# A change to a kernel

A Trainium2 kernel in Tile. Each change is traced through the code before it is run; then its result is given, and at the end why.

## The inputs

From the reference program:

~~~python
D_MODEL = 1024
BATCH = 1
SEQ = 256
DEPTH = 1
MEM_LEN = 256
DA_HEADS = 4
DA_HEAD_DIM = 64
DA_V_DIM = 2 * DA_HEAD_DIM
DA_QK_WIDTH = DA_HEADS * 2 * DA_HEAD_DIM
DA_WIDTH = DA_HEADS * DA_V_DIM
RW_HEADS = 4
RW_HEAD_DIM = 64
RW_WIDTH = RW_HEADS * RW_HEAD_DIM
RW_DECAY_LORA = 64
RW_AAA_LORA = 64
RW_GATE_LORA = 128
RW_COLS = 3 * RW_WIDTH + RW_DECAY_LORA + RW_AAA_LORA + RW_GATE_LORA
MEM_HEADS = 4
MEM_HEAD_DIM = 64
MEM_WIDTH = MEM_HEADS * MEM_HEAD_DIM
D_MIX = DA_WIDTH + RW_WIDTH + MEM_WIDTH
D_IN = 2 * DA_QK_WIDTH + DA_WIDTH + RW_COLS + MEM_WIDTH
Q_BLOCK = 128
N_GROUPS = 4
EXPERTS_PER_GROUP = 4
N_EXPERTS = N_GROUPS * EXPERTS_PER_GROUP
TOP_K_IN_GROUP = 2
D_EXPERT = 512
RMS_EPS = 1e-6
RW_GN_EPS = 64e-5
MASK_VALUE = -1e30
MIX = D_MODEL // 2
GM_CHUNK = 128
GM_GROUPS = 4
GM_GW = MIX // GM_GROUPS
CONV_WIDTH = 4
LRU_BLOCKS = 8
LRU_BW = MIX // LRU_BLOCKS
LRU_C = 8.0
N_HEADS = 8
HEAD_DIM = MIX // N_HEADS
N_KV = 2
HPG = N_HEADS // N_KV
CMP_LEN = 32
def setup_inputs(seed=0):
    out = dict(first_inputs(seed))
    for name, value in second_inputs(seed + 1).items():
        if name != "x":
            out[name + "_2"] = value
    return out
def setup_inputs(seed=0):
    import zlib
    import numpy as np
    out = dict(_drawn_inputs(seed))
    spreads = {}
    factors = {'da_lambda_q2': 2.914,
     'da_lambda_k2': 7.18,
     'rw_w2': 8.0,
     'rw_k_k': 24.27,
     'rw_k_a': 4.349,
     'rw_gn_w': 4.135,
     'rw_gn_b': 7.123,
     'mem_norm': 7.55,
     'mem_q_norm': 6.344,
     'mem_k_norm': 8.0,
     'b_group_router': 22.56,
     'b_expert_router': 5.154,
     'norm1_g_2': 3.232,
     'gm_norm_g_2': 8.0,
     'gm_b_2': 8.0,
     'lru_ba_2': 64.0,
     'lru_bx_2': 22.217,
     'cmp_pe_2': 64.0,
     'pool_scale_2': 5.785,
     'norm2_g_2': 4.63,
     'router_b_group_2': 8.0,
     'router_b_expert_2': 19.993,
     'final_norm_g_2': 8.471,
     'da_q_norm': 8.0,
     'da_k_norm': 2.892,
     'da_lambda_q1': 8.0,
     'da_lambda_k1': 8.0,
     'ffn_norm': 4.58,
     'conv_b_2': 7.07}
    for name, (base, spread) in spreads.items():
        noise = np.random.default_rng([zlib.crc32(name.encode()), seed]).standard_normal(out[name].shape)
        drawn = base * np.exp(spread * noise) if base else spread * noise
        out[name] = jnp.asarray(drawn.astype(out[name].dtype))
    for name, factor in factors.items():
        out[name] = (out[name] * factor).astype(out[name].dtype)
    return out
~~~

## The kernel

This version passes the check below. Parts that the changes do not touch are left out, as marked.

~~~python
import math
from contextlib import ExitStack
import concourse.bass as bass
import concourse.tile as tile
from concourse import mybir
from concourse.bass import ds
from concourse._compat import with_exitstack
import concourse._compat as _compat
def _warn_once_fixed(msg, *args, **kwargs):
    kwargs.pop("level", None)
    pass
_compat.warn_once_per_call_stack = _warn_once_fixed
# ... lines 13 to 21 left out
I32 = mybir.dt.int32
AF = mybir.ActivationFunctionType
OP = mybir.AluOpType
# ... lines 25 to 37 left out
SV_N = _c
# ... lines 39 to 43 left out
SV2_N = _c
# ... lines 45 to 49 left out
CC_N = _c
# ... lines 51 to 55 left out
C1_N = _c
# ... lines 57 to 61 left out
C2_N = _c
# ... lines 63 to 94 left out
class Build:
    def __init__(self, ctx, tc, A, out, taps=None, stop=None):
        self.ctx, self.tc, self.nc, self.A, self.out = ctx, tc, tc.nc, A, out
# ... lines 98 to 110 left out
    def al(self, *shape, top=False, tag=None):
        n = 1
        for k in shape:
            n *= k
        small = n <= 64
        m = -(-n // 16) * 16 if small else -(-n // 256) * 256
        spans = [(a, b) for a, b in self.free if b - a >= m and (b <= SMALL) == small]
        assert spans, (f"no room for {m * 4} bytes a partition; free {[(a, b - a) for a, b in self.free]}; "
                       f"live {sorted((a, m, t) for a, m, _, t in self.own.values())}")
        if top:
            a, b = spans[-1]
        else:
            a, b = min(spans, key=lambda x: (x[1] - x[0], x[0]))
        at = b - m if top else a
        self.free.remove((a, b))
        if at > a:
            self.free.append((a, at))
        if at + m < b:
            self.free.append((at + m, b))
        self.free.sort()
        v = self.view(self.arena[:, at:at + n], shape)
        self.own[id(v)] = (at, m, v, tag or sys._getframe(1).f_code.co_name + str(sys._getframe(1).f_lineno))
        self.used += m
        self.peak = max(self.peak, self.used)
        return v
    def fr(self, *views):
        for v in views:
            at, m = self.own.pop(id(v))[:2]
            self.used -= m
            self.free.append((at, at + m))
        self.free.sort()
        out = []
        for a, b in self.free:
            if out and out[-1][1] == a and a != SMALL:
                out[-1] = (out[-1][0], b)
            else:
                out.append((a, b))
        self.free = out
    def ps(self, name, tag):
        return self.psum.tile([128, 512], F32, name=name, tag=tag, bufs={"pj": 3, "rw": 3, "at": 2}[tag])
# ... lines 151 to 157 left out
    def mm3(self, out, l, r, start=True, stop=True):
        self.mm(out, l[0], r[0], start=start, stop=False)
        self.mm(out, l[0], r[1], start=False, stop=False)
        self.mm(out, l[1], r[0], start=False, stop=stop)
    def tr(self, out, in_):
        self.clock += 110
        self.nc.tensor.transpose(out, in_, self.C("ident")[:in_.shape[0], :in_.shape[0]])
    def C(self, n):
        for names, t in ((CC, self.cst), (C1, self.cst1), (C2, self.cst2)):
            if n in names:
                return t[:, names[n][0]:names[n][1]]
# ... lines 169 to 172 left out
    def weave(self, *streams):
        live = [[g, 0.0] for g in streams]
        while live:
            ok = [x for x in live if x[1] <= self.clock]
            if not ok:
                self.clock = min(x[1] for x in live)
                continue
            for x in ok:
                try:
                    lat = next(x[0])
                except StopIteration:
                    live.remove(x)
                    break
                if lat is None:
                    x[1] = self.clock + 50
                    continue
                x[1] = self.clock + lat
                break
    def wait(self, *flags):
        while not all(f in self.flags for f in flags):
            yield None
    def rsqrt(self, x, out=None):
        v = self.nc.vector
        n = x.shape[1]
        i, t, xh = self.al(n), self.al(n), self.al(n)
        y = out if out is not None else self.al(n)
        ii = i.bitcast(I32)
        v.tensor_scalar(ii, x.bitcast(I32), 1, None, op0=OP.arith_shift_right)
        v.tensor_scalar(y.bitcast(I32), ii, -1.0, float(0x5F3759DF), op0=OP.mult, op1=OP.add)
        v.tensor_scalar(xh, x, -0.5, None, op0=OP.mult)
        for _ in range(3):
            v.tensor_tensor(t, y, y, op=OP.mult)
            v.tensor_tensor(t, t, xh, op=OP.mult)
            v.scalar_tensor_tensor(y, t, 1.5, y, op0=OP.add, op1=OP.mult)
        self.fr(i, t, xh)
        return y
    def split(self, src, hi, lo, lo_engine=None):
# ... lines 210 to 226 stand in the diff
    def chunk(self, i):
        assert i in self.chunks, (i, self.at)
        return self.chunks[i]
    def bulk(self, subs, ahead=3):
        done = []
        def prep(s):
            i, pick, last, use = s
            n = self.wi % 4
            self.wi += 1
            src = pick(self.chunk(i))
            sh = src.shape[1:]
            w = self.wb[n]
            k = 1
            for x in sh:
                k *= x
            hi, lo = self.view(w[:, 0:k], sh), self.view(w[:, 512:512 + k], sh)
            self.split(src, hi, lo)
            if last:
                self.drop(i)
            return hi, lo
        for n, s in enumerate(subs):
            while len(done) < min(n + ahead, len(subs)):
                done.append(prep(subs[len(done)]))
            s[3](*done[n])
            yield 0
    def run(self):
        ctx, tc, nc, A = self.ctx, self.tc, self.nc, self.A
        pool = ctx.enter_context(tc.tile_pool(name="sb", bufs=1))
        self.psum = ctx.enter_context(tc.tile_pool(name="psum", bufs=1, space=bass.MemoryType.PSUM))
# ... lines 256 to 258 left out
        ar = pool.tile([128, ARENA_R], F32R, name="arena_r")
        self.RA, self.RB, self.RW = ar[:, 0:4096], ar[:, 4096:8192], ar[:, 8192:12288]
# ... lines 261 to 273 stand in the diff
        self.moe(1)
        self.tap("x2", self.x)
        if self.stop == "moe1":
            return
        self.ring_max = 10
        self.phase2()
        self.tap("x3", self.x)
        self.ring_max = 11
        self.moe(2)
        self.final()
    def plan(self):
        A = self.A
# ... lines 286 to 339 stand in the diff
        self.mT = (self.view(self.RB[:, 0:2048], (8, 256)), self.view(self.RB[:, 2048:4096], (8, 256)))
        sq = self.al(8, 256)
        for j in range(4):
            s.activation(sq[:, 2 * j:2 * j + 2], xT[:, 2 * j:2 * j + 2], AF.Square)
# ... lines 344 to 355 left out
        cb, sh = self.al(8, 257), self.al(8, 256)
        g.memset(cb[:, :, 0:1], 0.0)
        def shift(j):
# ... lines 359 to 362 left out
            for i in (2 * j, 2 * j + 1):
                v.scalar_tensor_tensor(sh[:, i], sh[:, i], self.V("mu", i), cb[:, i, 1:257], op0=OP.mult, op1=OP.add)
        self.weave(self.bulk([u for j, i in enumerate(self.W["rw"]) for u in self.fm_subs(i, hT, lambda j=j: shift(j))]))
        pt = self.ps("pts", "rw")
        self.sum_features(pt, sq)
        self.rs_x, self.em_x = self.token_stats(pt)
# ... lines 369 to 376 stand in the diff
        for c in range(2):
            for h in range(2):
                def use(hi, lo, c=c, h=h):
                    if c == 0 and h == 0:
                        self.fm_ps = self.ps("pp", "pj")
                    o = self.fm_ps[:, 256 * c:256 * c + 256]
                    for kk in range(4):
                        k = 4 * h + kk
                        self.mm3(o, (hi[:, kk], lo[:, kk]), (src[0][:, k], src[1][:, k]), start=k == 0, stop=k == 7)
                    if c == 1 and h == 1:
                        evac()
                subs.append((i, lambda w, c=c, h=h: w[:, 4 * h:4 * h + 4, 128 * c:128 * c + 128], c == 1 and h == 1, use))
        return subs
    def tm_subs(self, ids, src, evac, n=512, nk=8):
# ... lines 391 to 393 left out
        subs = []
        for j in range(steps):
            i = ids[j * len(ids) // steps]
            jj = j % (steps // len(ids))
            def use(hi, lo, j=j):
                if j == 0:
                    st["ps"] = [self.ps("pq", "pj") for _ in range(2)]
                for kk in range(per):
                    k = per * j + kk
                    for t in range(2):
                        sl = slice(128 * t, 128 * t + 128)
                        self.mm3(st["ps"][t][:, :n], (src[0][:, k, sl], src[1][:, k, sl]), (hi[:, kk], lo[:, kk]),
                                 start=k == 0, stop=k == nk - 1)
                if j == steps - 1:
                    for t in range(2):
                        evac(t, st["ps"][t])
# ... lines 410 to 417 left out
    def token_stats(self, pt, parts=1):
# ... lines 419 to 424 left out
        rs = self.rsqrt(ms)
        self.fr(ms)
        return rs, em
    def bulk1(self):
# ... lines 429 to 452 left out
        def scaled(dst, rs, flag, c0=0, c1=512):
# ... lines 454 to 458 left out
        def later(subs, n=2):
            i, pick, last, use = subs[n]
# ... lines 461 to 464 left out
            return subs
        hT, W = self.hT, self.W
        self.qT = self.al(4, 256)
        yield from self.bulk(self.tm_subs(W["qda"], hT, normed(self.qT, self.g8[:, 0:1], self.em_x, 8, "q")))
        self.kT = self.al(4, 256)
# ... lines 470 to 477 stand in the diff
            g.tensor_tensor(sqm, mT_f[:, 4 * h:4 * h + 4], mT_f[:, 4 * h:4 * h + 4], op=OP.mult)
            yield 3000
# ... lines 480 to 491 left out
            ev_v(t, pq)
        yield from self.bulk(later(self.tm_subs(W["memkv"], self.mT, ev)))
# ... lines 494 to 517 stand in the diff
                v.scalar_tensor_tensor(self.x[:, t, c], po[t][h], scale, self.x[:, t, c], op0=OP.mult, op1=OP.add)
    def heads64(self, pq, n, em):
        v, s = self.nc.vector, self.nc.scalar
        q3 = pq.rearrange("p (h e) -> p h e", e=64)
        sq, ss, qn = self.al(n, 64), self.al(n), self.al(n, 64)
        s.activation(sq, q3, AF.Square)
        v.tensor_reduce(ss, sq, axis=AX.X, op=OP.add)
        v.tensor_scalar(ss, ss, 1.0 / 64, em, op0=OP.mult, op1=OP.add)
        rs = self.rsqrt(ss)
# ... lines 527 to 529 left out
    def rwkv(self, sh):
        nc = self.nc
        v, s, g = nc.vector, nc.scalar, nc.gpsimd
        V, C, mm, al, fr = self.V, self.C, self.mm, self.al, self.fr
        r, k, vv, xwa, xg = sh[:, 0:2], sh[:, 2:4], sh[:, 4:6], sh[:, 6], sh[:, 7]
        T = lambda: al(2, 256)
# ... lines 536 to 542 left out
        s.activation(sg, xg, AF.Tanh, scale=0.5)
        v.tensor_scalar(sg, sg, 0.5, 0.5, op0=OP.mult, op1=OP.add)
        yield 1500
        pw = self.ps("pw", "rw").rearrange("p (c t) -> p c t", c=2)
# ... lines 547 to 554 left out
        s.activation(dec, dec, AF.Exp, scale=cdec, bias=cb_)
# ... lines 556 to 576 left out
        sk, AL, RH, be, ka, bh, kh = T(), T(), T(), T(), T(), T(), T()
# ... lines 578 to 581 left out
        g.tensor_tensor(be, kr, a, op=OP.mult)
        v.tensor_tensor(be, be, rA, op=OP.mult)
# ... lines 584 to 601 left out
        for lhs, dst, scaled in ((be, (LT, Mb), True), (ka, (Lk, Mk), False)):
            for h in range(2):
                pg = self.ps("pg", "rw").rearrange("p (q u t) -> p q u t", q=2, u=4)
# ... lines 605 to 622 left out
        for n, src in enumerate((AL, bh, kh, vv)):
# ... lines 624 to 638 left out
        u8 = lambda name: self.ps(name, "rw").rearrange("p (u t) -> p u t", u=8)
# ... lines 640 to 725 left out
        py = u8("py")
# ... lines 727 to 746 left out
        rs = self.rsqrt(var)
# ... lines 748 to 750 left out
        rk, bo, yt = T(), T(), T()
        g.tensor_tensor(rk, r, km, op=OP.mult)
# ... lines 753 to 761 left out
        pt = self.ps("pyt", "rw").rearrange("p (c t i) -> p c t i", c=2, t=2)
# ... lines 763 to 765 left out
        for c in range(2):
            s.activation(yt[:, c], pt[:, c].rearrange("p t i -> p (t i)"), AF.Identity, scale=V("gn_w", c), bias=V("gn_b", c))
        v.tensor_tensor(yt, yt, bo, op=OP.add)
        v.tensor_tensor(self.mix[:, 4:6], pgt, yt, op=OP.mult)
        fr(rk, bo, yt, Yn, km, sg, sh)
        self.tap("o_rw", self.mix[:, 4:6])
# ... lines 772 to 778 stand in the diff
        lp, nlam = al(2), al(1)
        v.tensor_tensor(lp[:, 0:1], V("lq1"), V("lk1"), op=OP.mult)
        v.tensor_tensor(lp[:, 1:2], V("lq2"), V("lk2"), op=OP.mult)
        yield from self.wait("v")
        qT, kT, va = self.qT, self.kT, self.va
        pl = self.ps("pl", "at")
        mm(pl[:, 0:2], self.ones, lp)
# ... lines 786 to 797 stand in the diff
            sc = al(2, 384)
            for m in range(2):
                hm = slice(64 * m, 64 * m + 64)
# ... lines 801 to 838 left out
        for b in range(2):
            po = self.ps("pda", "at")
# ... lines 841 to 847 left out
            sq, ss, on = al(4, 128), al(4), al(4, 128)
# ... lines 849 to 852 left out
            rs = self.rsqrt(ss)
# ... lines 854 to 866 left out
    def memattn(self):
        nc = self.nc
        v, s, g = nc.vector, nc.scalar, nc.gpsimd
        mm, al, fr = self.mm, self.al, self.fr
        yield from self.wait("km", "mv", "qm")
# ... lines 872 to 896 left out
        def out(c):
            po = self.ps("pmo", "at")
# ... lines 899 to 922 left out
        out(1)
# ... lines 924 to 942 stand in the diff
        first = self.C("first")[:, None, :].to_broadcast([128, 2, 4])
        bc = lambda m: m[:, :, None].to_broadcast([128, 2, 4])
        def top(x, m, oh):
            v.tensor_reduce(m, x, axis=AX.X, op=OP.max)
            v.tensor_tensor(oh, x, bc(m), op=OP.is_equal)
# ... lines 948 to 967 left out
        d, w1, w2 = al(2), al(2), al(2)
        v.tensor_tensor(d, m2, m1, op=OP.subtract)
        s.activation(d, d, AF.Exp)
        v.scalar_tensor_tensor(w1, d, 1.0, p, op0=OP.add, op1=OP.mult)
        v.reciprocal(w1, w1)
        v.tensor_tensor(w2, w1, d, op=OP.mult)
        gate, mask = al(2, 16), al(2, 16)
        v.tensor_tensor(ge, o1, bc(w1), op=OP.mult)
        v.tensor_tensor(e2, o2, bc(w2), op=OP.mult)
        v.tensor_tensor(ge, ge, e2, op=OP.add)
        v.tensor_tensor(o1, o1, o2, op=OP.add)
        for dst, x in ((gate, ge), (mask, o1)):
            v.tensor_tensor(dst.rearrange("p t (g e) -> p t g e", g=4), gob,
                            x[:, :, None, :].to_broadcast([128, 2, 4, 4]), op=OP.mult)
        fr(gm, go, m1, o1, m2, o2, ge, p, em, el, e2, d, w1, w2)
        return gate, mask
    def moe(self, li):
        tc, nc, A = self.tc, self.nc, self.A
# ... lines 986 to 1018 stand in the diff
        mm(pr[:, 16:32], C("ustrict"), mask[:, 1], start=False, stop=True)
        mm(pr[:, 32:48], C("ones"), mask[:, 0], start=True, stop=False)
        mm(pr[:, 32:48], C("ones"), mask[:, 1], start=False, stop=True)
        rk, cnt = al(2, 16), al(1)
        v.scalar_tensor_tensor(rk, pr[:, 0:32].rearrange("p (t e) -> p t e", t=2), 1.0, mask, op0=OP.add, op1=OP.mult)
        v.tensor_reduce(cnt, pr[:, 32:48], axis=AX.X, op=OP.max)
        cnti = al(1).bitcast(I32)
# ... lines 1026 to 1034 stand in the diff
        xe = {}
        for p in range(8):
            if p % 2 == 0:
                xe[p // 2] = al(8, 256)
                oq = [OH[:, t, 2 * p:2 * p + 4].rearrange("p e s -> p (e s)") for t in range(2)]
                for k2 in range(4):
                    pg = self.ps("pga", "at").rearrange("p (k s) -> p k s", k=2)
                    for k in range(2):
                        c = 256 * k2 + 128 * k
# ... lines 1044 to 1050 stand in the diff
            pgu = []
            for m in range(2):
                po = self.ps("pgu", "pj")
                pgu.append(po)
# ... lines 1055 to 1078 left out
            hT = al(4, 128)
# ... lines 1080 to 1099 left out
            for t in range(2):
                for hf in range(2):
                    c = slice(512 * hf, 512 * hf + 512)
                    po = self.ps("psx", "rw")
                    mm(po, OHT[:, p, 128 * t:128 * t + 128], yh[:, c], start=True, stop=False)
                    mm(po, OHT[:, p, 128 * t:128 * t + 128], yl[:, c], start=False, stop=True)
# ... lines 1106 to 1114 stand in the diff
        src = self.A[f"moe{li}"]
        most = nc.values_load(cnti[0:1, 0:1], min_val=0, max_val=256,
                              skip_runtime_bounds_check_because="a count of 256 tokens")
        xT, w, hT = al(8, 256), al(2048), al(4, 256)
        th, hh = al(512), al(512)
        g2, g3 = al(2, 16), al(2, 16)
        with tc.If(most > 64):
            for t in range(2):
                for h in range(2):
                    c = slice(512 * h, 512 * h + 512)
                    v.tensor_tensor(th, xh[:, t, c].bitcast(F32), xl[:, t, c].bitcast(F32), op=OP.add)
# ... lines 1126 to 1132 stand in the diff
                for ab in range(2):
                    def load(j):
                        nc.sync.dma_start(w, src[ds(i + (j + ab), 1)].rearrange("a p f -> (a p) f"))
                    pgu = [[self.ps("pgd", tag) for _ in range(2)] for tag in ("pj", "rw")]
# ... lines 1137 to 1160 left out
                    for t in range(2):
                        for hf in range(2):
                            c = slice(512 * hf, 512 * hf + 512)
                            v.tensor_tensor(self.x[:, t, c], py[t][hf], self.x[:, t, c], op=OP.add)
                v.tensor_copy(g3, g2)
                v.tensor_copy(g2[:, :, 0:14], g3[:, :, 2:16])
# ... lines 1167 to 1175 stand in the diff
    def gelu2(self, x, out):
        v, s = self.nc.vector, self.nc.scalar
# ... lines 1178 to 1181 left out
        s.activation(q, q, AF.Tanh, scale=math.sqrt(2.0 / math.pi))
        v.scalar_tensor_tensor(out, q, 1.0, x, op0=OP.add, op1=OP.mult)
        self.fr(q)
    def phase2(self):
# ... lines 1186 to 1197 stand in the diff
            pt = self.ps("pht2", "at").rearrange("p (k t) -> p k t", k=2)
            for k in range(2):
                for t in range(2):
                    c = 256 * k2 + 128 * k
                    self.tr(pt[:, k, 128 * t:128 * t + 128], xs[:, t, c:c + 128])
            for k in range(2):
                kk = 2 * k2 + k
# ... lines 1205 to 1212 left out
    def bulk2(self):
        nc, A = self.nc, self.A
        v, s, g = nc.vector, nc.scalar, nc.gpsimd
        al, fr, hT, W = self.al, self.fr, self.hT, self.W
# ... lines 1217 to 1224 left out
        def kv(j):
            if j == 0:
                s.copy(self.kc_f, tw())
            else:
                s.copy(self.KA, tw()[:, :, 0:128])
                s.copy(self.KB, tw()[:, :, 128:256])
# ... lines 1231 to 1238 stand in the diff
        pg = self.ps("png", "at")
        self.gt = al(2, 24)
        for t in range(2):
            for k in range(8):
                self.mm(pg[:, 24 * t:24 * t + 24], hf[:, k, 128 * t:128 * t + 128], wg[:, k], start=k == 0, stop=k == 7)
# ... lines 1244 to 1249 left out
        yield from fm("rec2", lambda j: s.copy(self.rc[:, 2 * j:2 * j + 2, 3:259], tw()), "rec")
        self.u2, self.g2_ = al(4, 256), al(4, 256)
# ... lines 1252 to 1258 stand in the diff
            self.gelu2(p, y)
            q, ss = al(512), al(1)
            s.activation(q, y, AF.Square, accum_out=ss)
            v.tensor_scalar(ss, ss, 1.0 / 512, 4e-6, op0=OP.mult, op1=OP.add)
            r = self.rsqrt(ss)
# ... lines 1264 to 1269 left out
        self.xd = al(4, 272)
        g.memset(self.xd[:, :, 0:16], 0.0)
        yield from fm("xd2", lambda j: s.copy(self.xd[:, 2 * j:2 * j + 2, 16:272], tw()), "xd")
        ma = al(8, 256)
        order = (0, 3, 1, 2)
        for m, n in enumerate(order):
            yield from self.wait(f"y{n}")
            y = self.ysT.pop(n)
            rb = self.view(self.RB[:, 2048 * (m % 2):2048 * (m % 2) + 2048], (2, 4, 256))
# ... lines 1279 to 1282 left out
            for d in range(4):
# ... lines 1284 to 1287 left out
                subs = self.fm_subs(W["mg2"][4 * m + d], hT, gate_)
                for c in range(2):
                    def use(hi, lo, c=c):
                        if c == 0:
                            st["p"] = self.ps("pbr", "pj").rearrange("p (c t) -> p c t", c=2)
                        for k in range(4):
                            self.mm3(st["p"][:, c], (hi[:, k], lo[:, k]), (yp[0][:, k], yp[1][:, k]), start=k == 0, stop=k == 3)
                        if c == 1:
                            t = st["t"]
                            o = ma[:, 2 * d:2 * d + 2]
                            if m == 0:
                                v.scalar_tensor_tensor(o, t, 1.0, st["p"], op0=OP.add, op1=OP.mult)
                            else:
                                v.scalar_tensor_tensor(t, t, 1.0, st["p"], op0=OP.add, op1=OP.mult)
                                g.tensor_tensor(o, o, t, op=OP.add)
                            fr(t)
# ... lines 1304 to 1322 stand in the diff
            for c2 in range(2):
                for n in range(2):
                    gi = 2 * c + c2
                    self.mm(pm[:, c2, n], self.vn[:, n, 128 * gi:128 * gi + 128], ws[:, gi])
# ... lines 1327 to 1336 left out
    def rglru(self):
        nc, A = self.nc, self.A
        v, s, g = nc.vector, nc.scalar, nc.gpsimd
        V, al, fr = self.V, self.al, self.fr
# ... lines 1341 to 1344 left out
        s.activation(e, z, AF.Exp, scale=-1.0)
# ... lines 1346 to 1355 left out
        v.scalar_tensor_tensor(a4, a4, 2.0, z, op0=OP.mult, op1=OP.add)
        v.tensor_scalar(a4, a4, 4.0, None, op0=OP.mult)
# ... lines 1358 to 1365 stand in the diff
            v.tensor_scalar(xc[:, c], rc[:, c, 0:256], V("conv_w", c), V("conv_b", c), op0=OP.mult, op1=OP.add)
            for k in range(1, 4):
# ... lines 1368 to 1372 left out
        for n, dst in enumerate((ra, ri)):
# ... lines 1374 to 1384 left out
        s.activation(sq, ra, AF.Tanh, scale=0.5)
        s.activation(ra, ra, AF.Exp, scale=-1.0)
# ... lines 1387 to 1396 left out
        yield from self.wait("gate")
# ... lines 1398 to 1402 left out
    def pool(self):
        nc, A = self.nc, self.A
# ... lines 1405 to 1412 stand in the diff
        prev, cur = xd, pa
        for i, w in enumerate((2, 4, 8, 16)):
            d = w // 2
            lo = w - 1
            g.tensor_tensor(cur[:, i:4, lo:272], prev[:, i:4, lo:272], prev[:, i:4, lo - d:272 - d], op=OP.add)
            sums.append(cur[:, i, 16:272])
            prev, cur = cur, (pb if cur is pa else pa)
        po = al(4, 256)
# ... lines 1421 to 1439 left out
    def nsa(self):
        nc, A = self.nc, self.A
        v, s, g = nc.vector, nc.scalar, nc.gpsimd
# ... lines 1443 to 1454 stand in the diff
            src = self.kc_f[:, c]
            blk = bass.AP(tensor=src.tensor, offset=src.offset, ap=[list(src.ap[0]), [1, 32], [16, 15]])
            g.tensor_tensor(kb, blk, pe[:, c, :, None].to_broadcast([128, 32, 15]), op=OP.add)
# ... lines 1458 to 1467 left out
        s.activation(q, q, AF.Tanh, scale=math.sqrt(2.0 / math.pi))
# ... lines 1469 to 1490 left out
        yield from self.wait("v")
# ... lines 1492 to 1494 left out
        for j in range(4):
# ... lines 1496 to 1544 left out
            po = self.ps("pno", "rw")
# ... lines 1546 to 1561 left out
def pack(i):
# ... lines 1563 to 1565 left out
    c_ = np.ascontiguousarray
# ... lines 1567 to 1569 left out
    def tmc(w):
        d, f = w.shape
        k = 2048 // f
        return c_(w.reshape(d // (128 * k), k, 128, f).transpose(0, 2, 1, 3))
    o["x"] = c_(a["x"][0])
    o["xT"] = c_(a["x"][0].T.reshape(8, 128, 256).transpose(1, 0, 2))
    o["memT"] = c_(a["mem"][0].T.reshape(8, 128, 256).transpose(1, 0, 2))
    o["pos"] = c_(a["positions"])
    w = a["w_in"][0]
    o["w_rw"] = fmc(w[:, 1536:2560])
    for n, c in (("w_qda", 0), ("w_kda", 512), ("w_vda", 1024)):
# ... lines 1581 to 1587 stand in the diff
        sv = np.zeros((128, n), np.float32)
        for key, x in src.items():
            x = np.asarray(x).reshape(-1)
# ... lines 1591 to 1596 left out
    src = {n: a[s][0] for n, s in (("attn_norm", "attn_norm"), ("mem_norm", "mem_norm"), ("mu", "rw_mu"), ("w0", "rw_w0"),
# ... lines 1598 to 1605 left out
    def experts(wg, wu, wd):
        out = np.empty((8, 3, 2, 2, 128, 2048), np.float32)
        for m, w in enumerate((wg, wu)):
            out[:, m] = w.reshape(8, 2, 2, 4, 128, 512).transpose(0, 2, 1, 4, 3, 5).reshape(8, 2, 2, 128, 2048)
        out[:, 2] = wd.reshape(8, 2, 2, 2, 128, 1024).transpose(0, 2, 1, 4, 3, 5).reshape(8, 2, 2, 128, 2048)
        return out.reshape(96, 128, 2048)
    o["moe1"] = experts(a["w_e_gate"][0], a["w_e_up"][0], a["w_e_down"][0])
    o["moe2"] = experts(a["moe_w_gate_2"][0], a["moe_w_up_2"][0], a["moe_w_down_2"][0])
    for n, gw, ew, gbias, ebias, fg in ((1, "w_group_router", "w_expert_router", "b_group_router", "b_expert_router", "ffn_norm"),
                                        (2, "router_w_group_2", "router_w_expert_2", "router_b_group_2", "router_b_expert_2", "norm2_g_2")):
# ... lines 1616 to 1622 stand in the diff
    o["w2_q"] = fmc(heads)
    kv = w[:, 2560:3328]
    o["w2_kv"] = fmc(np.concatenate([kv[:, 0:256], kv[:, 256:384], kv[:, 512:640]], 1))
    o["w2_tk"] = tmc(np.concatenate([kv[:, 384:512], kv[:, 640:768]], 1))
# ... lines 1627 to 1633 left out
    br = a["w_branch_2"][0].copy()
    br[2] = br[2].reshape(2, 4, 64, 1024).transpose(1, 0, 2, 3).reshape(512, 1024)
# ... lines 1636 to 1658 left out
def kernel(**inputs):
# ... lines 1660 to 1671 left out
    for i, (shape, dtype) in enumerate(_OUTS):
        dt = _mybir.dt.from_np(_np.dtype(dtype))
        outs.append(nc.dram_tensor(f"out_{i}_dram", shape, dt, kind="ExternalOutput").ap())
# ... lines 1675 to 1678 left out
~~~

## The check

Each version is built for the chip and then run in the instruction-level simulator with its race detector on. The run must end, and the outputs must be finite and agree with the reference within bounds. A version can fail by a data race, a semaphore race, a deadlock, NaN or inf, wrong values, a read of memory that it has not written, or a refusal by the build. The simulator fills memory that was never written with NaN and refuses most reads of bytes that still belong to an earlier tile. Tile gives a tile its slot at its first write; tiles of one tag take their slots in the order in which the code first writes them, while other ready work may be reordered; a deadlock over slots is found when the kernel is built. The race detector takes semaphore waits and drains, with what follows from them, as order. Queue order serves between TensorE's matmuls and transposes, except in the row-tile case below; on another engine it does not order a compute instruction's write after an earlier compute instruction's read, whatever the distance. It also counts as data races, when nothing orders them, two engines on one PSUM bank and 32-partition quadrant, reads included; two matmuls from different row tiles of one tiling mode into one bank and quadrant; and two Pool instructions in which different Q7 cores both read or both write the same 16 partitions, the cores being counted from each operand's start partition. A wait on an engine's compute instruction covers its earlier compute instructions. Most reads of SBUF or PSUM bytes last written under another tensor's name are refused, padding included.

## Change 1, to the kernel above

~~~diff
--- before.py
+++ after.py
@@ -210,17 +210,29 @@
         self.nc.scalar.copy(hi, src)
         (lo_engine or self.nc.vector).tensor_tensor(lo, src, hi.bitcast(F32), op=OP.subtract)
     def add_chunk(self, src, *shape):
-        self.loads.append((src, shape))
+        self.loads.append((src, shape, None))
         return len(self.loads) - 1
-    def pump(self, upto=None):
-        while self.at < len(self.loads) and len(self.chunks) < self.ring_max:
-            if upto is not None and self.at >= upto:
+    def add_small(self, name, src, *shape):
+        self.loads.append((src, shape, name))
+    @staticmethod
+    def row(src, n):
+        return bass.AP(tensor=src.tensor, offset=src.offset, ap=[[0, 128], [1, n]])
+    def pump(self):
+        while self.at < len(self.loads):
+            src, shape, name = self.loads[self.at]
+            if name is None and len(self.chunks) >= self.ring_max:
                 break
-            src, shape = self.loads[self.at]
-            t = self.al(*shape, top=True)
-            self.nc.sync.dma_start(t, src)
-            self.chunks[self.at] = t
+            t = self.al(*shape, top=name is None, tag=name)
+            d = t.bitcast(I32) if name == "pos" else t
+            for dst, x in zip((d[:, 0:2], d[:, 2:258]), src) if name == "pos" else ((d, src),):
+                self.nc.sync.dma_start(dst, x)
+            if name is None:
+                self.chunks[self.at] = t
+            else:
+                self.small[name] = t
             self.at += 1
+    def take(self, name):
+        return self.small.pop(name)
     def drop(self, i):
         self.fr(self.chunks.pop(i))
         self.pump()
@@ -261,13 +273,11 @@
         self.wb = [self.RW[:, 1024 * i:1024 * i + 1024] for i in range(4)]
         self.wi = 0
         self.free, self.own, self.used, self.peak = [(0, SMALL), (SMALL, ARENA)], {}, 0, 0
-        self.loads, self.chunks, self.at = [], {}, 0
+        self.loads, self.chunks, self.small, self.at = [], {}, {}, 0
         self.ring_max = 7
         self.clock = 0.0
         self.flags = set()
         self.cst1 = self.cst2 = self.sv = self.sv2 = None
-        self.cst = self.al(CC_N)
-        self.x = self.al(2, 1024)
         self.plan()
         self.phase1()
         self.ring_max = 11
@@ -286,54 +296,75 @@
         self.W = {}
         def cols(name, src, *shape):
             self.W[name] = [self.add_chunk(src[j], *shape) for j in range(src.shape[0])]
-        cols("rw", A["w_rw"], 8, 256)
+        small = self.add_small
+        small("xT", A["xT"], 8, 256)
+        small("sv", A["sv"], SV_N)
+        cols("rw", A["w_rw"][0:1], 8, 256)
+        small("cst", A["cst"], CC_N)
+        rw = self.W["rw"]
+        cols("rw", A["w_rw"][1:4], 8, 256)
+        self.W["rw"] = rw + self.W["rw"]
+        small("cst1", A["cst1"], C1_N)
+        small("lora", A["lora"], 256)
+        small("g2", A["g2"], 256)
         cols("qda", A["w_qda"], 4, 512)
+        small("pos", (A["pos"].rearrange("a (t p) -> p (a t)", p=128), self.row(A["pos"], 256)), 258)
         cols("kda", A["w_kda"], 4, 512)
         cols("vda", A["w_vda"], 4, 512)
+        small("memT", A["memT"], 8, 256)
         cols("qmem", A["w_qmem"], 8, 256)
         cols("memkv", A["w_memkv"], 4, 512)
+        def experts(n, after=None):
+            src = A[f"moe{n}"]
+            self.W[f"moe{n}"] = []
+            for j in range(96):
+                if j == 72:
+                    after()
+                self.W[f"moe{n}"].append(self.add_chunk(src[j], *((4, 512) if j % 12 < 8 else (2, 1024))))
+        def router(n):
+            small(f"wr{n}", A[f"wr{n}"], 8, 20)
+            small(f"br{n}", self.row(A[f"br{n}"], 20), 20)
+            small(f"ffn{n}", A[f"ffn{n}"], 8)
+        router(1)
+        small("x", A["x"].rearrange("(t p) d -> p t d", p=128), 2, 1024)
         cols("out", A["w_out"], 2, 1024)
-        def experts(name):
-            src = A[name]
-            self.W[name] = [self.add_chunk(src[j], *((4, 512) if j % 12 < 8 else (2, 1024))) for j in range(96)]
-        experts("moe1")
+        def consts2():
+            small("cst2", A["cst2"], C2_N)
+            small("sv2", A["sv2"], SV2_N)
+        experts(1, consts2)
         cols("q2", A["w2_q"], 8, 256)
         cols("kv2", A["w2_kv"], 8, 256)
         cols("tk2", A["w2_tk"], 8, 256)
+        small("cmp_pe", A["cmp_pe"], 2, 32)
+        small("cmp_w2", A["cmp_w2"], 2, 64)
+        small("cmp_w1", A["cmp_w1"], 2, 32, 64)
+        small("w2_g", A["w2_g"], 8, 24)
         cols("rec2", A["w2_rec"], 8, 256)
+        small("lru_w", A["lru_w"], 2, 4, 128)
         cols("u2", A["w2_u"], 8, 256)
+        small("gm_g", self.row(A["gm_g"], 512), 512)
         cols("v2", A["w2_v"], 4, 512)
+        small("gm_ws", A["gm_wsT"], 4, 128)
+        small("gm_b", self.row(A["gm_b"], 512), 512)
         cols("gate2", A["w2_gate"], 8, 256)
         cols("xd2", A["w2_xd"], 8, 256)
+        small("pool_w", A["pool_w"], 4, 128)
         self.W["mg2"], self.W["br2"] = [], []
         for n in range(4):
             for d in range(4):
                 self.W["mg2"].append(self.add_chunk(A["w2_mg"][4 * n + d], 8, 256))
                 if d % 2 == 0:
                     self.W["br2"].append(self.add_chunk(A["w2_br"][2 * n + d // 2], 2, 4, 256))
+        router(2)
         cols("out2", A["w2_out"], 2, 1024)
-        experts("moe2")
+        experts(2, lambda: small("final", self.row(A["final"], 1024), 1024))
     def phase1(self):
         tc, nc, A = self.tc, self.nc, self.A
         v, s, g = nc.vector, nc.scalar, nc.gpsimd
-        self.cst1, self.sv = self.al(C1_N), self.al(SV_N)
-        xT = self.al(8, 256)
-        nc.sync.dma_start(xT, A["xT"])
-        nc.sync.dma_start(self.sv, A["sv"])
-        self.pump(2)
-        nc.sync.dma_start(self.cst1, A["cst1"])
-        nc.sync.dma_start(self.cst, A["cst"])
-        l2, g2 = self.al(256), self.al(256)
-        nc.sync.dma_start(l2, A["lora"])
-        nc.sync.dma_start(g2, A["g2"])
-        self.l2, self.g2 = l2, g2
-        self.pump(5)
-        pos = self.al(258)
-        pi = pos.bitcast(I32)
-        nc.sync.dma_start(pi[:, 0:2], A["pos"].rearrange("a (t p) -> p (a t)", p=128))
-        nc.sync.dma_start(pi[:, 2:258], bass.AP(tensor=A["pos"].tensor, offset=A["pos"].offset, ap=[[0, 128], [1, 256]]))
-        nc.sync.dma_start(self.x, A["x"].rearrange("(t p) d -> p t d", p=128))
         self.pump()
+        xT = self.take("xT")
+        self.cst, self.cst1, self.sv = self.take("cst"), self.take("cst1"), self.take("sv")
+        self.l2, self.g2 = l2, g2 = self.take("lora"), self.take("g2")
         self.ones, self.zeros = self.C("ones"), self.al(64)
         v.memset(self.zeros, 0.0)
         self.hT = hT = (self.view(self.RA[:, 0:2048], (8, 256)), self.view(self.RA[:, 2048:4096], (8, 256)))
@@ -369,8 +400,8 @@
         self.fr(cb, sq, rsb)
         self.tap("sh", sh)
         self.mix = mix = self.al(8, 256)
-        self.weave(self.rwkv(sh), self.diff(pos), self.memattn(), self.bulk1())
-        self.fr(mix, self.cst1, self.sv, l2, g2, pos, self.zeros, self.rs_x, self.em_x)
+        self.weave(self.rwkv(sh), self.diff(), self.memattn(), self.bulk1())
+        self.fr(mix, self.cst1, self.sv, l2, g2, self.zeros, self.rs_x, self.em_x)
         self.tap("x1", self.x)
     def fm_subs(self, i, src, evac, nu=2):
         subs = []
@@ -470,8 +501,7 @@
         yield from self.bulk(later(self.tm_subs(W["kda"], hT, normed(self.kT, self.V("dak"), self.em_x, 8, "k"))))
         self.va = self.al(2, 512)
         yield from self.bulk(later(self.tm_subs(W["vda"], hT, scaled(self.va, self.rs_x, "v"))))
-        mT_f = self.al(8, 256)
-        nc.sync.dma_start(mT_f, self.A["memT"])
+        mT_f = self.take("memT")
         pt = self.ps("pts", "rw")
         for h in range(2):
             sqm = self.al(4, 256)
@@ -494,24 +524,31 @@
         yield 1500
         flush()
         self.fr(rs_m, em_m)
-        yield from self.wait("o_rw", "o_mem", "o_da")
         mx = (self.view(self.RA[:, 0:2048], (8, 256)), self.view(self.RA[:, 2048:4096], (8, 256)))
-        for k in range(4):
-            self.split(self.mix[:, 2 * k:2 * k + 2], mx[0][:, 2 * k:2 * k + 2], mx[1][:, 2 * k:2 * k + 2])
-        yield from self.out_proj(W["out"], mx, 1.0)
-    def out_proj(self, ids, src, scale):
+        self.x = self.take("x")
+        yield from self.wait("o_da", "o_mem")
+        yield from self.out_proj(W["out"], mx, 1.0, (("o_da", self.mix, 0), ("o_da", self.mix, 2),
+                                                     ("o_mem", self.mix, 6), ("o_rw", self.mix, 4)))
+    def out_proj(self, ids, dst, scale, parts):
         v = self.nc.vector
-        po = [[self.ps("po", "pj") if t == 0 else self.ps("po", "rw") for _ in range(2)] for t in range(2)]
-        subs = []
+        po = None
         for j, i in enumerate(ids):
+            flag, src, c = parts[j]
+            yield from self.wait(flag)
+            hi_, lo_ = dst[0][:, 2 * j:2 * j + 2], dst[1][:, 2 * j:2 * j + 2]
+            self.split(src[:, c:c + 2], hi_, lo_)
+            if po is None:
+                po = [[self.ps("po", "pj") if t == 0 else self.ps("po", "at") for _ in range(2)] for t in range(2)]
+            subs = []
             for kk in range(2):
                 for h in range(2):
-                    def use(hi, lo, k=2 * j + kk, h=h):
+                    def use(hi, lo, kk=kk, h=h, j=j, hi_=hi_, lo_=lo_):
                         for t in range(2):
                             sl = slice(128 * t, 128 * t + 128)
-                            self.mm3(po[t][h], (src[0][:, k, sl], src[1][:, k, sl]), (hi, lo), start=k == 0, stop=k == 7)
+                            self.mm3(po[t][h], (hi_[:, kk, sl], lo_[:, kk, sl]), (hi, lo), start=j == 0 and kk == 0,
+                                     stop=j == 3 and kk == 1)
                     subs.append((i, lambda w, kk=kk, h=h: w[:, kk, 512 * h:512 * h + 512], kk == 1 and h == 1, use))
-        yield from self.bulk(subs)
+            yield from self.bulk(subs)
         for t in range(2):
             for h in range(2):
                 c = slice(512 * h, 512 * h + 512)
@@ -772,7 +809,7 @@
         self.flags.add("o_rw")
         self.ring_max += 3
         self.pump()
-    def diff(self, pos):
+    def diff(self):
         nc = self.nc
         v, s, g = nc.vector, nc.scalar, nc.gpsimd
         V, C, mm, al, fr = self.V, self.C, self.mm, self.al, self.fr
@@ -786,12 +823,13 @@
         s.activation(lp, pl[:, 0:2], AF.Exp)
         v.tensor_scalar(nlam, lp[:, 1:2], lp[:, 0:1], -0.2, op0=OP.subtract, op1=OP.add)
         pf, D = al(258), al(384)
+        pos = self.take("pos")
         v.tensor_copy(pf, pos.bitcast(I32))
         v.tensor_scalar(D[:, 0:256], pf[:, 2:258], pf[:, 1:2], None, op0=OP.subtract)
         v.tensor_scalar(D[:, 256:384], pf[:, 2:130], pf[:, 0:1], None, op0=OP.subtract)
         d2 = D[:, 128:384].rearrange("p (a b) -> p a b", a=2)
         v.tensor_tensor(d2, d2, C("causal")[:, None, :].to_broadcast([128, 2, 128]), op=OP.add)
-        fr(pf, lp)
+        fr(pf, lp, pos)
         seg = (slice(256, 384), slice(0, 256))
         aT, st = {}, {}
         def scores(h):
@@ -924,19 +962,15 @@
         fr(qm, km, mv)
         self.tap("o_mem", self.mix[:, 6:8])
         self.flags.add("o_mem")
-    def token_rms(self, junk, eps=1e-6):
+    def token_rms(self, eps=1e-6):
         v, s = self.nc.vector, self.nc.scalar
-        ss = self.al(2)
+        ss, junk = self.al(2), self.al(1024)
         for t in range(2):
             s.activation(junk, self.x[:, t], AF.Square, accum_out=ss[:, t:t + 1])
         v.tensor_scalar(ss, ss, 1.0 / 1024, eps, op0=OP.mult, op1=OP.add)
         rs = self.rsqrt(ss)
-        self.fr(ss)
+        self.fr(ss, junk)
         return rs
-    def bcast(self, src, n):
-        t = self.al(n)
-        self.nc.sync.dma_start(t, bass.AP(tensor=src.tensor, offset=src.offset, ap=[[0, 128], [1, n]]))
-        return t
     def route(self, lg):
         v, s = self.nc.vector, self.nc.scalar
         al, fr = self.al, self.fr
@@ -986,33 +1020,32 @@
         v, s, g = nc.vector, nc.scalar, nc.gpsimd
         mm, al, fr, C = self.mm, self.al, self.fr, self.C
         W = self.W[f"moe{li}"]
-        gb = self.bcast(A[f"ffn{li}"], 1024)
-        wr = al(8, 20)
-        nc.sync.dma_start(wr, A[f"wr{li}"])
-        rb = self.bcast(A[f"br{li}"], 20)
-        xn = al(2, 1024)
-        rs = self.token_rms(xn[:, 1])
+        wr, rb, gain = self.take(f"wr{li}"), self.take(f"br{li}"), self.take(f"ffn{li}")
+        x = self.x
+        v.tensor_tensor(wr, wr, gain[:, :, None].to_broadcast([128, 8, 20]), op=OP.mult)
         xh, xl = (self.view(self.RA[:, 2048 * i:2048 * i + 2048], (2, 1024)) for i in range(2))
         xT = al(8, 256)
         for t in range(2):
-            v.scalar_tensor_tensor(xn[:, t], self.x[:, t], rs[:, t:t + 1], gb, op0=OP.mult, op1=OP.mult)
             for h in range(2):
-                pt = self.ps("pxt", "at")
+                pt = self.ps("pxt", ("at", "rw")[h])
                 for k in range(4):
                     c = 512 * h + 128 * k
-                    self.tr(pt[:, 128 * k:128 * k + 128], xn[:, t, c:c + 128])
-                s.copy(xT[:, 4 * h:4 * h + 4, 128 * t:128 * t + 128], pt.rearrange("p (k i) -> p k i", k=4))
+                    self.tr(pt[:, 128 * k:128 * k + 128], x[:, t, c:c + 128])
+                (v.tensor_copy if h else s.copy)(xT[:, 4 * h:4 * h + 4, 128 * t:128 * t + 128], pt.rearrange("p (k i) -> p k i", k=4))
+        rs = self.token_rms()
         lg = al(2, 20)
-        pl = self.ps("plg", "at")
+        pl = self.ps("plg", "pj")
         for t in range(2):
             for k in range(8):
                 mm(pl[:, 20 * t:20 * t + 20], xT[:, k, 128 * t:128 * t + 128], wr[:, k], start=k == 0, stop=k == 7)
-        v.tensor_tensor(lg, pl[:, 0:40].rearrange("p (t e) -> p t e", t=2), rb[:, None, :].to_broadcast([128, 2, 20]), op=OP.add)
         for t in range(2):
-            self.split(xn[:, t], xh[:, t], xl[:, t], lo_engine=g)
-        fr(xT, xn, gb, wr, rs)
+            v.scalar_tensor_tensor(lg[:, t], pl[:, 20 * t:20 * t + 20], rs[:, t:t + 1], rb, op0=OP.mult, op1=OP.add)
+        fr(xT, wr)
         gate, mask = self.route(lg)
-        fr(rb, lg)
+        for t in range(2):
+            s.mul(xh[:, t], x[:, t], rs[:, t:t + 1])
+            v.scalar_tensor_tensor(xl[:, t], x[:, t], rs[:, t:t + 1], xh[:, t].bitcast(F32), op0=OP.mult, op1=OP.subtract)
+        fr(rb, lg, rs)
         pr = self.ps("prk", "at")
         mm(pr[:, 0:16], C("ustrict"), mask[:, 0])
         mm(pr[:, 16:32], C("ones"), mask[:, 0], start=True, stop=False)
@@ -1026,9 +1059,11 @@
         v.tensor_copy(cnti, cnt)
         OH = self.view(self.RB[:, 0:2048], (2, 16, 64))
         OHT = self.view(self.RB[:, 2048:4096], (8, 256))
-        for t in range(2):
-            v.tensor_tensor(OH[:, t], C("iota1")[:, None, :].to_broadcast([128, 16, 64]),
-                            rk[:, t, :, None].to_broadcast([128, 16, 64]), op=OP.is_equal)
+        for e in (slice(0, 4), slice(4, 16)):
+            for t in range(2):
+                n = e.stop - e.start
+                v.tensor_tensor(OH[:, t, e], C("iota1")[:, None, :].to_broadcast([128, n, 64]),
+                                rk[:, t, e, None].to_broadcast([128, n, 64]), op=OP.is_equal)
         gs, gsum = al(8), self.ps("pgs", "at")
         OHf = OH.bitcast(F32)
         ys = [(self.RW[:, 2048 * i:2048 * i + 1024], self.RW[:, 2048 * i + 1024:2048 * i + 2048]) for i in range(2)]
@@ -1044,7 +1079,8 @@
                         for t in range(2):
                             for x in (xh, xl):
                                 mm(pg[:, k], x[:, t, c:c + 128], oq[t], start=t == 0 and x is xh, stop=t == 1 and x is xl)
-                    s.copy(xe[p // 2][:, 2 * k2:2 * k2 + 2], pg)
+                    for k in range(2):
+                        s.mul(xe[p // 2][:, 2 * k2 + k], pg[:, k], gain[:, 2 * k2 + k:2 * k2 + k + 1])
             x_ = xe[p // 2]
             s0 = 128 * (p % 2)
             ck = lambda j: self.chunk(W[12 * p + j])
@@ -1106,9 +1142,11 @@
                     v.tensor_tensor(self.x[:, t, c], po, self.x[:, t, c], op=OP.add)
             if p % 2 == 1:
                 fr(xe.pop(p // 2))
-        self.overflow(li, cnti, rk, gate, xh, xl)
-        fr(gate, mask, rk, cnt, gs)
-    def overflow(self, li, cnti, rk, gate, xh, xl):
+            if p == 3:
+                self.overflow(li, cnti, rk, gate, xh, xl, gain)
+                fr(gate, mask, rk, cnt)
+        fr(gs, gain)
+    def overflow(self, li, cnti, rk, gate, xh, xl, gain):
         tc, nc = self.tc, self.nc
         v, s = nc.vector, nc.scalar
         mm, al, fr = self.mm, self.al, self.fr
@@ -1126,7 +1164,7 @@
                     pt = self.ps("pxt", "at")
                     for k in range(4):
                         self.tr(pt[:, 128 * k:128 * k + 128], th[:, 128 * k:128 * k + 128])
-                    s.copy(xT[:, 4 * h:4 * h + 4, 128 * t:128 * t + 128], pt.rearrange("p (k i) -> p k i", k=4))
+                        s.mul(xT[:, 4 * h + k, 128 * t:128 * t + 128], pt[:, 128 * k:128 * k + 128], gain[:, 4 * h + k:4 * h + k + 1])
             v.tensor_scalar(g2, rk, 64.5, 0.5, op0=OP.is_gt, op1=OP.mult)
             v.tensor_tensor(g2, g2, gate, op=OP.mult)
             with tc.For_i(0, 96, 12) as i:
@@ -1167,9 +1205,9 @@
         fr(xT, w, hT, th, hh, g2, g3)
     def final(self):
         nc = self.nc
-        gb = self.bcast(self.A["final"], 1024)
+        gb = self.take("final")
         o = self.al(2, 1024)
-        rs = self.token_rms(o[:, 1])
+        rs = self.token_rms()
         for t in range(2):
             nc.vector.scalar_tensor_tensor(o[:, t], self.x[:, t], rs[:, t:t + 1], gb, op0=OP.mult, op1=OP.mult)
             nc.sync.dma_start(self.out[0, 128 * t:128 * t + 128], o[:, t])
@@ -1186,12 +1224,10 @@
         nc, A = self.nc, self.A
         v, s, g = nc.vector, nc.scalar, nc.gpsimd
         al, fr = self.al, self.fr
-        self.cst2, self.sv2 = al(C2_N), al(SV2_N)
-        nc.sync.dma_start(self.cst2, A["cst2"])
-        nc.sync.dma_start(self.sv2, A["sv2"])
+        self.cst2, self.sv2 = self.take("cst2"), self.take("sv2")
         self.hT = hT = (self.view(self.RA[:, 0:2048], (8, 256)), self.view(self.RA[:, 2048:4096], (8, 256)))
         xs = al(2, 1024)
-        rs = self.token_rms(xs[:, 1])
+        rs = self.token_rms()
         for t in range(2):
             v.tensor_scalar(xs[:, t], self.x[:, t], rs[:, t:t + 1], None, op0=OP.mult)
         for k2 in range(4):
@@ -1231,8 +1267,7 @@
         yield from fm("kv2", kv, "k")
         self.vs = al(2, 256)
         yield from self.bulk(self.tm_subs(W["tk2"], hT, lambda t, p: s.copy(self.vs[:, t], p[:, 0:256]), n=256))
-        wg = al(8, 24)
-        nc.sync.dma_start(wg, A["w2_g"])
+        wg = self.take("w2_g")
         hf = al(8, 256)
         for k in range(8):
             g.tensor_tensor(hf[:, k], hT[0][:, k].bitcast(F32), hT[1][:, k].bitcast(F32), op=OP.add)
@@ -1252,7 +1287,7 @@
         flat = lambda t, j: t[:, 2 * j:2 * j + 2].rearrange("p a b -> p (a b)")
         yield from fm("u2", lambda j: self.gelu2(self.fm_ps, flat(self.u2, j)), "u")
         self.vn = al(2, 512)
-        gmg = self.bcast(A["gm_g"], 512)
+        gmg = self.take("gm_g")
         sv = al(2)
         def vnorm(t, p):
             y = self.vn[:, t]
@@ -1304,19 +1339,15 @@
                     subs.append((W["br2"][2 * m + d // 2],
                                  lambda w, c=c, d=d: w[:, d % 2, :, 128 * c:128 * c + 128], c == 1 and d % 2 == 1, use))
                 yield from self.bulk(subs)
-        mx = hT
-        for k in range(4):
-            self.split(ma[:, 2 * k:2 * k + 2], mx[0][:, 2 * k:2 * k + 2], mx[1][:, 2 * k:2 * k + 2])
+        yield from self.out_proj(W["out2"], hT, 0.5, [("xd", ma, 2 * j) for j in range(4)])
         fr(ma)
-        yield from self.out_proj(W["out2"], mx, 0.5)
     def gmlp(self):
         nc, A = self.nc, self.A
         v, s, g = nc.vector, nc.scalar, nc.gpsimd
         yield from self.wait("gv")
-        ws = self.al(4, 128)
-        nc.sync.dma_start(ws, A["gm_wsT"])
+        ws = self.take("gm_ws")
         g.affine_select(ws, ws, pattern=[[0, 4], [1, 128]], compare_op=OP.is_ge, fill=0.0, base=0, channel_multiplier=-1)
-        gmb = self.bcast(A["gm_b"], 512)
+        gmb = self.take("gm_b")
         y = self.al(4, 256)
         for c in range(2):
             pm = self.ps("pgm", "rw").rearrange("p (c n t) -> p c n t", c=2, n=2)
@@ -1358,8 +1389,7 @@
         v.tensor_scalar(b8[:, 0:4], V("lru_ba"), 0.5, None, op0=OP.mult)
         v.tensor_scalar(b8[:, 4:8], V("lru_bx"), 0.5, None, op0=OP.mult)
         yield from self.wait("rec")
-        wl = al(2, 4, 128)
-        nc.sync.dma_start(wl, A["lru_w"])
+        wl = self.take("lru_w")
         rc = self.rc
         xc = al(4, 256)
         for c in range(4):
@@ -1405,8 +1435,7 @@
         v, s, g = nc.vector, nc.scalar, nc.gpsimd
         al, fr = self.al, self.fr
         yield from self.wait("xd")
-        pw = al(4, 128)
-        nc.sync.dma_start(pw, A["pool_w"])
+        pw = self.take("pool_w")
         xd = self.xd
         pa, pb = al(4, 272), al(4, 272)
         sums = []
@@ -1443,12 +1472,7 @@
         mm, al, fr, C = self.mm, self.al, self.fr, self.C
         halves = (slice(0, 64), slice(64, 128))
         yield from self.wait("k")
-        pe = al(2, 32)
-        nc.sync.dma_start(pe, A["cmp_pe"])
-        w2 = al(2, 64)
-        nc.sync.dma_start(w2, A["cmp_w2"])
-        w1 = al(2, 32, 64)
-        nc.sync.dma_start(w1, A["cmp_w1"])
+        pe, w2, w1 = self.take("cmp_pe"), self.take("cmp_w2"), self.take("cmp_w1")
         ph = self.ps("pch", "rw")
         for c in range(2):
             kb = al(32, 15)
@@ -1581,7 +1605,8 @@
         o[n] = tmc(w[:, c:c + 512])
     o["w_qmem"] = tmc(w[:, 2560:2816])
     o["w_memkv"] = tmc(a["w_mem_kv"][0])
-    o["w_out"] = tmc(a["w_out"][0])
+    wo = a["w_out"][0]
+    o["w_out"] = tmc(np.concatenate([wo[0:512], wo[768:1024], wo[512:768]], 0))
     o["lora"] = np.concatenate([a["rw_w2"][0], a["rw_a2"][0]], 0)
     o["g2"] = c_(a["rw_g2"][0])
     def vectors(names, n, src):
@@ -1616,7 +1641,7 @@
         wr = np.concatenate([a[gw][0], a[ew][0]], 1)
         o[f"wr{n}"] = c_(wr.reshape(8, 128, 20).transpose(1, 0, 2))
         o[f"br{n}"] = np.concatenate([a[gbias][0], a[ebias][0]])
-        o[f"ffn{n}"] = c_(a[fg][0])
+        o[f"ffn{n}"] = c_(a[fg][0].reshape(8, 128).T)
     o["final"] = c_(a["final_norm_g_2"])
     w = a["w_in_2"][0]
     heads = w[:, 2048:2560].reshape(1024, 2, 4, 64).transpose(0, 2, 1, 3).reshape(1024, 512)
~~~

### Trace

1. Hunks in order.
- `add_chunk`/`add_small`/`pump`/`take`: one load list. Named loads ignore `ring_max`, go to the arena bottom and land in `self.small`.
- `run`: `self.small` is added; `cst` and `x` are no longer allocated there.
- `plan`: small loads are interleaved with chunks; `experts(n, after)` inserts loads at j == 72.
- `phase1`: direct DMAs are replaced by one `pump()` and `take`s. `diff` takes and frees `pos`.
- `bulk1`/`out_proj`: splits per chunk, tags `pj` x2 and `at` x2, new order da, da, mem, rw; `w_out` rows are permuted in `pack`.
- `token_rms`: allocates its own junk. `bcast` is removed.
- `moe`: the norm gain is folded into `wr` and `xe`; `x` is transposed raw; `plg` moves to `pj`, half of `pxt` to `rw`; OH is built in two expert ranges.
- `overflow` moves to p == 3, with gain applied on evacuation and frees of gate, mask, rk, cnt.
- `final`, `phase2` and its branches: takes replace DMAs.
- `pack`: `ffn` becomes [128, 8].

2. Can a `take` come before its load, giving a KeyError? First pump, `ring_max` 7: xT, sv, rw0, cst, rw1-3, cst1, lora, g2 (4 chunks), qda0-1 (6), pos, kda0 (7), then stop at kda1. The takes of xT, cst, cst1, sv, lora and g2 are all met, and `pos` is already present. `memT` follows vda; its take follows the vda bulk, in which `self.chunk(i)` asserted vda1 was loaded. A small entry right after a loaded chunk is loaded in the same `while` pass, because only `name is None` can break. `x` sits after memkv and is taken after the memkv bulk. `wr1`, `br1`, `ffn1` come before `x`.

3. Later takes by the same rule. `cst2` and `sv2` precede moe1 chunk 72 and are taken after chunk 95. The `cmp_*` entries follow tk2, taken on flag "k". When moe1 ends, 11 chunks are ahead: q2 2, kv2 2, tk2 1, rec2 2, u2 2, v2 2 = 11, so every `cmp_*`, `w2_g`, `lru_w`, `gm_g`, `gm_ws`, `gm_b` is in. `pool_w` follows xd2 and is taken after "xd". `router(2)` precedes out2, which is consumed before `moe(2)`; `final` precedes moe2 chunk 72. All are written by DMA into the same arena tile, so the name rule holds.

4. Does `W["rw"]` lose its first chunk? `rw = self.W["rw"]` keeps [id0]; the second `cols` sets three ids, and `rw + self.W["rw"]` gives four in order.

5. `pos`: `d = t.bitcast(I32)`, with destinations d[:, 0:2] and d[:, 2:258] zipped with the rearranged AP and `row(A["pos"], 256)`. Together they cover all 258 words. `fr(pf, lp, pos)` uses the stored view, so `id(v)` matches; `pos` is read only by `tensor_copy(pf, ...)` before that, and `phase1` no longer frees it.

6. Does `out_proj` pair rows with the right features? `mix` holds da in 0:4, rw in 4:6, mem in 6:8. `w_out` is tiled with f = 1024, so k = 2 and chunk j covers 256 rows. The permuted rows are 0:512, 768:1024, 512:768. Chunk 2 is mem, `parts[2]` is (`o_mem`, 6); chunk 3 is rw, `parts[3]` is (`o_rw`, 4). Start fires at j == 0, kk == 0 for each (t, h) bank, stop at j == 3, kk == 1. Each of the four groups has its own bank, so no `first_mm` clears another's bits, the hazard the Trainium skill's PSUM page describes.

7. Slot deadlock? `po` takes two of three `pj` and both `at` slots, then waits for `o_rw`. If `rwkv` needed `at` the build would find a cycle. Its printed tiles (`pw`, `pg`, `u8`, `py`, `pyt`) are all "rw". `diff` and `memattn` use `at`, and `yield from self.wait("o_da", "o_mem")` is before `po`. In phase 2 the loop has waited for y0, y3, y1, y2, so the branches are through their outputs. The `rw` tag, formerly used by `po`, is now left to `rwkv`. No cycle appears in the printed lines.

8. `mx` is RA, which is hT. It is overwritten while `rwkv` still runs; `rwkv` takes `sh`, and bulk1's hT matmuls precede in program order. Tile derives the WAR waits. In phase 2, `dst` is hT after the last `mg2` use, and `fr(ma)` now follows its last read.

9. Gain algebra. `ffn` column k, partition p is feature 128k+p, the same layout as `wr`. Logits become rs·Σ x·(g·wr) + rb, matching the earlier form. `scalar_tensor_tensor(lg[:, t], pl..., rs..., rb)` has one PSUM input, legal by the PSUM page's one-PSUM-tensor limit for VectorE. `xe` row 2·k2+k is features 256·k2+128·k onward, and the gain column is 2·k2+k. In overflow, th block k of half h is gain column 4h+k. The hand-over x·rs = xh + xl is preserved by `xl = x·rs − xh`, with xh rounded first and Tile ordering the read.

10. Is `s.mul` with a [128, 1] operand legal? The Trainium skill's ScalarE page allows scale as a per-partition pointer operand and PSUM input, so `pg[:, k]` times `gain[:, ...]` fits. In overflow the PE writes block k+1 of the bank that ScalarE reads for block k; Tile serializes accesses by different engines to one bank.

11. Name shadowing in `moe`: `x = self.x` is rebound by `for x in (xh, xl)`, but its last use as residual is in the `xl` line above; later code writes `self.x[...]`. OH ranges 0:4 and 4:16 cover all 16 experts, so no byte of OH is unwritten.

12. Overflow at p == 3: does later work lose anything? It reads xh and xl (RA), rk, gate and gain, and adds to `self.x`; the main loop only adds to `self.x`, so order is immaterial up to rounding. p = 4..7 still read RA, OH and OHT; the printed overflow lines write only arena scratch and `self.x`. Is gate read after its free? `gs` is computed in left-out loop lines, so that read cannot be placed. If it were per p, gate's 32 words lie in the small region. The only printed small load that can arrive before moe1 ends is `cmp_pe` (64 words), once 90 chunks are dropped (5 chunks lie between moe1 and it, 11 ahead), well into p = 7; in moe2 `final` is large. No clobbering is shown.

13. gsum (`at`) may be alive at p == 3 if it is filled late. `pxt` also uses `at`, and `pgd` uses `pj` and `rw`. The allocation of overflow's `py` is left out.

14. Space: `x` now arrives late, the overflow scratch of about 6144 words does not coincide with the early phase-2 loads (`cmp_w1` 4096 words and others), and `xe` is freed before overflow at p == 3. ARENA is left out, so no total can be formed.

15. Remaining: `token_rms` junk is 1024 words freed after use; `affine_select` on the taken `ws` is unchanged; the `junk` write and `accum_out` target are distinct. `fr` of taken views works because the stored object itself is returned.

16. Weighing: the riskiest new access is `po` on both `at` slots while `rwkv` runs, closed by the `rw`-only tiles and the `wait("o_da", "o_mem")`. Next are the gate free at p == 3 and the arena packing, both resting on unprinted lines. No fault follows from the printed code, so the forecast is a pass.

Verdict before the run: it passes the check (chance of passing: 77 in 100).

### Result

The version passed the check.

## Why change 1 passed

A near version deadlocked:

~~~text
DeadlockException: Deadlock detected!
Tile pmt_1838 (needed by I-1839, InstMatmult from kernel.py::164) is waiting for a slot of tag 'at' of pool 'psum' (bufs=2); all of that tag's slots are held by po_1791, po_1792.
If the tiles on a line above must be live at the same time, raise bufs= for their tag or give some of them another tag.
  line 1699, in kernel: with _tile.TileContext(nc) as tc:
~~~

From that version to this one:

~~~diff
--- before.py
+++ after.py
@@ -527,4 +527,5 @@
         mx = (self.view(self.RA[:, 0:2048], (8, 256)), self.view(self.RA[:, 2048:4096], (8, 256)))
         self.x = self.take("x")
+        yield from self.wait("o_da", "o_mem")
         yield from self.out_proj(W["out"], mx, 1.0, (("o_da", self.mix, 0), ("o_da", self.mix, 2),
                                                      ("o_mem", self.mix, 6), ("o_rw", self.mix, 4)))
~~~

The change moves half of `po` from tag `rw` to `at`, so output projection can start while `rwkv` is still running. `ps` gives `at` two buffers, and `po` takes both for t == 1. They stay held until the last chunk's matmuls and the evacuation, and the third and fourth chunks need `o_mem` and `o_rw`.

What keeps this right is `yield from self.wait("o_da", "o_mem")`, placed before `out_proj`. `memattn` sets `o_mem` at its end, and `diff`, whose last lines are left out, presumably sets `o_da` likewise, so by then every phase 1 `at` tile of theirs has been emitted ahead of `po`. Only `rwkv` remains, and its printed tiles are all `rw`.

The near version lacks exactly that line. `out_proj` then waits only for `o_da` before it creates `po`. The message shows `po_1791` and `po_1792` holding both slots while `pmt_1838` waits for one. `pmt` is not printed; likely it belongs to `memattn`, the remaining printed user of `at`. The third chunk needs `memattn`'s result, `memattn` needs a slot, and the slots are freed only after that chunk.

The deciding rule, from the message and the stated slot order, is that a held slot is not released for a later tile whose result its holder needs. The build stops there, so nothing reached a chip. Chip behaviour of the passing version: not run.

The trace in hindsight. The forecast was right. Step 7 decided it: it counted two `pj` and both `at` slots, found `rwkv`'s printed tiles all on `rw`, and named the wait on `o_da` and `o_mem`; the near version's deadlock is what that wait prevents. Step 12 is unsupported where it calls `cmp_pe` the only printed small load before moe1 ends. It passes over `cst2` and `sv2`, which arrive in p = 5 (72 chunks less 11 ahead) and whose widths `C2_N` and `SV2_N` are left out. The pass settles step 7's left-out `rwkv` tiles, step 12's left-out `gs` lines, step 13's guess about `gsum` and `py`, and step 14's unformed space total, for the checker only.

To carry over. When a long-lived accumulator takes every slot of a shared PSUM tag and is then fed in stages, check that each stream that uses that tag and whose result it still awaits has already emitted its last tile of that tag, for instance by a flag wait before the first write.
